# Host-side repacking of the dense weights (w_ada, w_in, w_attn_o, w_hy_o, w_out) into ring-slot tiles, with the sync queue's loads rewritten to fetch one tile by index

A Trainium2 kernel in raw Bass, reviewed for correctness before it was run.

## The reference

~~~python
import math
import jax
import jax.numpy as jnp
from jax import lax
import numpy as np
D_MODEL = 2048
BATCH = 1
SEQ = 128
DEPTH = 1
DEC_BATCH = 1
DEC_SEQ = 256
PAST_LEN = 128
GRID_W = 64
N_HEADS = 16
N_KV_HEADS = 4
HEAD_DIM = D_MODEL // N_HEADS
Q_WIDTH = N_HEADS * HEAD_DIM
KV_WIDTH = N_KV_HEADS * HEAD_DIM
HY_WIDTH = D_MODEL // 2
HY_SHORT_K = 3
HY_EMB_DIM = 33
HY_FILTER_HIDDEN = 64
HY_FAST_DECAY = 0.3
HY_SLOW_DECAY = 1.5
HY_DECAY_TARGET = 1e-2
N_BRANCH = 2
IN_WIDTH = Q_WIDTH + 2 * KV_WIDTH + 3 * HY_WIDTH + N_BRANCH * D_MODEL
N_EXPERTS = 16
EXPERT_FF = D_MODEL // 2
CAPACITY_FACTOR = 2
Q_BLOCK = 128
ROPE_THETA = 10000.0
NORM_EPS = 1e-6
kernel_name = 'hybrid_diffusion_attn_hyena_ec_step'
def rms_norm(x, g):
    xf = x.astype(jnp.float32)
    y = xf * lax.rsqrt(jnp.mean(xf * xf, axis=-1, keepdims=True) + NORM_EPS)
    return (y * g.astype(jnp.float32)).astype(x.dtype)
def modulate(x, shift, scale):
    return x * (1.0 + scale) + shift
def ada_modulation(cond, w_ada, b_ada):
    mod = jax.nn.silu(cond) @ w_ada + b_ada
    return jnp.split(mod[:, None, :], 6, axis=-1)
def axial_rope(x):
    L = x.shape[1]
    n_rows = L // GRID_W
    rows = jnp.repeat(jnp.arange(n_rows, dtype=jnp.float32), GRID_W)
    cols = jnp.tile(jnp.arange(GRID_W, dtype=jnp.float32), n_rows)
    half = HEAD_DIM // 2
    inv_freq = ROPE_THETA ** (-jnp.arange(0, half, 2, dtype=jnp.float32) / half)
    xf = x.astype(jnp.float32)
    def rot(xa, pos):
        ang = pos[:, None] * inv_freq[None, :]
        cos = jnp.cos(ang)[None, :, None, :]
        sin = jnp.sin(ang)[None, :, None, :]
        x1, x2 = jnp.split(xa, 2, axis=-1)
        return jnp.concatenate([x1 * cos - x2 * sin, x2 * cos + x1 * sin], axis=-1)
    out = jnp.concatenate([rot(xf[..., :half], rows), rot(xf[..., half:], cols)], axis=-1)
    return out.astype(x.dtype)
def blocked_attention(q, k, v):
    B, L, H, d = q.shape
    kv = k.shape[2]
    g = H // kv
    nb = L // Q_BLOCK
    qb = q.reshape(B, nb, Q_BLOCK, kv, g, d).transpose(1, 0, 2, 3, 4, 5)
    scale = d ** -0.5
    def one_block(qblk):
        s = jnp.einsum('bqkgd,bskd->bkgqs', qblk, k, preferred_element_type=jnp.float32) * scale
        p = jax.nn.softmax(s, axis=-1).astype(v.dtype)
        return jnp.einsum('bkgqs,bskd->bqkgd', p, v)
    o = lax.map(one_block, qb)
    return o.transpose(1, 0, 2, 3, 4, 5).reshape(B, L, H * d)
def centred_short_conv(u, w, b):
    L = u.shape[1]
    pad = HY_SHORT_K // 2
    up = jnp.pad(u, ((0, 0), (pad, pad), (0, 0)))
    y = b
    for i in range(HY_SHORT_K):
        y = y + up[:, i:i + L] * w[i]
    return y
def hyena_filter(L, f1_w, f1_b, sin_freq, f2_w, f2_b, f3_w):
    f32 = jnp.float32
    t = jnp.linspace(0.0, 1.0, L, dtype=f32)
    bands = (HY_EMB_DIM - 1) // 2
    w = 2.0 * math.pi * jnp.arange(L, dtype=f32) / L
    f = jnp.linspace(1e-4, bands - 1, bands, dtype=f32)
    ang = w[:, None] * f[None, :]
    z = jnp.concatenate([t[:, None], jnp.cos(ang), -jnp.sin(ang)], axis=-1)
    freq = sin_freq.astype(f32)
    h = jnp.sin(freq * (z @ f1_w.astype(f32) + f1_b.astype(f32)))
    h = jnp.sin(freq * (h @ f2_w.astype(f32) + f2_b.astype(f32)))
    h = h @ f3_w.astype(f32)
    max_decay = math.log(HY_DECAY_TARGET) / HY_FAST_DECAY
    min_decay = math.log(HY_DECAY_TARGET) / HY_SLOW_DECAY
    deltas = jnp.abs(jnp.linspace(min_decay, max_decay, HY_WIDTH, dtype=f32))
    decay = jnp.exp(-t[:, None] * deltas[None, :])
    h_fwd = h[:, :HY_WIDTH] * decay
    h_bwd = h[:, HY_WIDTH:] * decay
    return jnp.concatenate([h_fwd, jnp.zeros((1, HY_WIDTH), f32), h_bwd[1:][::-1]], axis=0)
def long_conv(u, h2, skip):
    L = u.shape[1]
    uf = jnp.fft.rfft(u.astype(jnp.float32), n=2 * L, axis=1)
    hf = jnp.fft.rfft(h2, n=2 * L, axis=0)
    y = jnp.fft.irfft(uf * hf[None], n=2 * L, axis=1)[:, :L]
    return (y + u.astype(jnp.float32) * skip.astype(jnp.float32)).astype(u.dtype)
def parallel_mixer(h, p, ctx_k, ctx_v):
    B, L, _ = h.shape
    proj = h @ p['w_in']
    o1 = Q_WIDTH
    o2 = o1 + KV_WIDTH
    o3 = o2 + KV_WIDTH
    o4 = o3 + 3 * HY_WIDTH
    q = rms_norm(proj[..., :o1].reshape(B, L, N_HEADS, HEAD_DIM), p['q_norm_g'])
    k = rms_norm(proj[..., o1:o2].reshape(B, L, N_KV_HEADS, HEAD_DIM), p['k_norm_g'])
    v = proj[..., o2:o3].reshape(B, L, N_KV_HEADS, HEAD_DIM)
    hy = proj[..., o3:o4]
    gate_attn, gate_hy = jnp.split(proj[..., o4:], N_BRANCH, axis=-1)
    if ctx_k is None:
        k_all, v_all = k, v
    else:
        q = axial_rope(q)
        k_all = jnp.concatenate([axial_rope(k), ctx_k.astype(k.dtype)], axis=1)
        v_all = jnp.concatenate([v, ctx_v.astype(v.dtype)], axis=1)
    y_attn = blocked_attention(q, k_all, v_all) @ p['w_attn_o']
    hy = centred_short_conv(hy, p['hy_conv_w'], p['hy_conv_b'])
    x0, x1, vh = jnp.split(hy, 3, axis=-1)
    filt = hyena_filter(L, p['hy_f1_w'], p['hy_f1_b'], p['hy_sin_freq'],
                        p['hy_f2_w'], p['hy_f2_b'], p['hy_f3_w'])
    z = long_conv(vh * x1, filt, p['hy_skip'])
    y_hy = (x0 * z) @ p['w_hy_o']
    merged = jax.nn.sigmoid(gate_attn) * y_attn + jax.nn.sigmoid(gate_hy) * y_hy
    return merged @ p['w_out'], k, v
def expert_choice_ffn(h, p):
    B, L, D = h.shape
    n = B * L
    cap = CAPACITY_FACTOR * n // N_EXPERTS
    xs = h.reshape(n, D)
    aff = jax.nn.softmax((xs @ p['w_router']).astype(jnp.float32), axis=-1)
    g, idx = lax.top_k(aff.T, cap)
    xe = xs[idx]
    a = jnp.einsum('ecd,edf->ecf', xe, p['w_exp_gate'])
    u = jnp.einsum('ecd,edf->ecf', xe, p['w_exp_up'])
    ye = jnp.einsum('ecf,efd->ecd', jax.nn.silu(a) * u, p['w_exp_down']) * g[..., None].astype(h.dtype)
    out = jnp.zeros((n, D), h.dtype).at[idx.reshape(-1)].add(ye.reshape(-1, D))
    return out.reshape(B, L, D)
def trunk_layer(x, mods, p, ctx_k, ctx_v):
    shift1, scale1, gate1, shift2, scale2, gate2 = mods
    h = modulate(rms_norm(x, p['g_pre_mix']), shift1, scale1)
    m, k, v = parallel_mixer(h, p, ctx_k, ctx_v)
    x = x + gate1 * rms_norm(m, p['g_post_mix'])
    h = modulate(rms_norm(x, p['g_pre_ffn']), shift2, scale2)
    f = expert_choice_ffn(h, p)
    x = x + gate2 * rms_norm(f, p['g_post_ffn'])
    return x, k, v
def setup_inputs(seed: int = 0) -> dict:
    key = jax.random.key(seed)
    ks = jax.random.split(key, 32)
    f32 = jnp.float32
    def nrm(k, shape, scale):
        return jax.random.normal(k, shape, f32) * scale
    def gain(k, shape):
        return 1.0 + 0.05 * jax.random.normal(k, shape, f32)
    D = D_MODEL
    H = HY_FILTER_HIDDEN
    return {
        'x_prompt': nrm(ks[0], (BATCH, SEQ, D), 1.0),
        'x_sample': nrm(ks[1], (DEC_BATCH, DEC_SEQ, D), 1.0),
        'cache_k_ctx': nrm(ks[2], (DEC_BATCH, DEPTH, PAST_LEN, N_KV_HEADS, HEAD_DIM), 1.0),
        'cache_v_ctx': nrm(ks[3], (DEC_BATCH, DEPTH, PAST_LEN, N_KV_HEADS, HEAD_DIM), 1.0),
        'c': nrm(ks[4], (DEC_BATCH, D), 1.0),
        'c_ctx': nrm(ks[5], (D,), 1.0),
        'w_ada': nrm(ks[6], (DEPTH, D, 6 * D), 0.2 * D ** -0.5),
        'b_ada': nrm(ks[7], (DEPTH, 6 * D), 0.02),
        'g_pre_mix': gain(ks[8], (DEPTH, D)),
        'g_post_mix': gain(ks[9], (DEPTH, D)),
        'g_pre_ffn': gain(ks[10], (DEPTH, D)),
        'g_post_ffn': gain(ks[11], (DEPTH, D)),
        'w_in': nrm(ks[12], (DEPTH, D, IN_WIDTH), D ** -0.5),
        'q_norm_g': gain(ks[13], (DEPTH, HEAD_DIM)),
        'k_norm_g': gain(ks[14], (DEPTH, HEAD_DIM)),
        'w_attn_o': nrm(ks[15], (DEPTH, Q_WIDTH, D), Q_WIDTH ** -0.5),
        'hy_conv_w': nrm(ks[16], (DEPTH, HY_SHORT_K, 3 * HY_WIDTH), HY_SHORT_K ** -0.5),
        'hy_conv_b': nrm(ks[17], (DEPTH, 3 * HY_WIDTH), 0.02),
        'hy_f1_w': nrm(ks[18], (DEPTH, HY_EMB_DIM, H), HY_EMB_DIM ** -0.5),
        'hy_f1_b': nrm(ks[19], (DEPTH, H), 0.02),
        'hy_sin_freq': gain(ks[20], (DEPTH, H)),
        'hy_f2_w': nrm(ks[21], (DEPTH, H, H), H ** -0.5),
        'hy_f2_b': nrm(ks[22], (DEPTH, H), 0.02),
        'hy_f3_w': nrm(ks[23], (DEPTH, H, 2 * HY_WIDTH), 0.02 * H ** -0.5),
        'hy_skip': nrm(ks[24], (DEPTH, HY_WIDTH), 0.5),
        'w_hy_o': nrm(ks[25], (DEPTH, HY_WIDTH, D), HY_WIDTH ** -0.5),
        'w_out': nrm(ks[26], (DEPTH, D, D), D ** -0.5),
        'w_router': nrm(ks[27], (DEPTH, D, N_EXPERTS), D ** -0.5),
        'w_exp_gate': nrm(ks[28], (DEPTH, N_EXPERTS, D, EXPERT_FF), D ** -0.5),
        'w_exp_up': nrm(ks[29], (DEPTH, N_EXPERTS, D, EXPERT_FF), D ** -0.5),
        'w_exp_down': nrm(ks[30], (DEPTH, N_EXPERTS, EXPERT_FF, D), EXPERT_FF ** -0.5),
    }
def reference(x_prompt, x_sample, cache_k_ctx, cache_v_ctx, c, c_ctx, w_ada, b_ada,
              g_pre_mix, g_post_mix, g_pre_ffn, g_post_ffn, w_in, q_norm_g, k_norm_g,
              w_attn_o, hy_conv_w, hy_conv_b, hy_f1_w, hy_f1_b, hy_sin_freq, hy_f2_w,
              hy_f2_b, hy_f3_w, hy_skip, w_hy_o, w_out, w_router, w_exp_gate, w_exp_up,
              w_exp_down):
    x = x_prompt
    y = x_sample
    new_k = []
    new_v = []
    for l in range(DEPTH):
        p = {
            'g_pre_mix': g_pre_mix[l], 'g_post_mix': g_post_mix[l],
            'g_pre_ffn': g_pre_ffn[l], 'g_post_ffn': g_post_ffn[l],
            'w_in': w_in[l], 'q_norm_g': q_norm_g[l], 'k_norm_g': k_norm_g[l],
            'w_attn_o': w_attn_o[l], 'hy_conv_w': hy_conv_w[l], 'hy_conv_b': hy_conv_b[l],
            'hy_f1_w': hy_f1_w[l], 'hy_f1_b': hy_f1_b[l], 'hy_sin_freq': hy_sin_freq[l],
            'hy_f2_w': hy_f2_w[l], 'hy_f2_b': hy_f2_b[l], 'hy_f3_w': hy_f3_w[l],
            'hy_skip': hy_skip[l], 'w_hy_o': w_hy_o[l], 'w_out': w_out[l],
            'w_router': w_router[l], 'w_exp_gate': w_exp_gate[l],
            'w_exp_up': w_exp_up[l], 'w_exp_down': w_exp_down[l],
        }
        mods_ctx = ada_modulation(c_ctx[None, :], w_ada[l], b_ada[l])
        x, k_ctx, v_ctx = trunk_layer(x, mods_ctx, p, None, None)
        new_k.append(k_ctx)
        new_v.append(v_ctx)
        mods_lat = ada_modulation(c, w_ada[l], b_ada[l])
        y, _, _ = trunk_layer(y, mods_lat, p, cache_k_ctx[:, l], cache_v_ctx[:, l])
    state_k_ctx = jnp.stack(new_k, axis=1)
    state_v_ctx = jnp.stack(new_v, axis=1)
    return (x, y, state_k_ctx, state_v_ctx)
_drawn_inputs = setup_inputs
def setup_inputs(seed=0):
    import zlib
    import numpy as np
    out = dict(_drawn_inputs(seed))
    spreads = {}
    factors = {'cache_k_ctx': 4.871,
     'cache_v_ctx': 3.754,
     'g_post_mix': 6.65,
     'g_post_ffn': 8.0,
     'q_norm_g': 8.0,
     'hy_conv_b': 8.0,
     'hy_f1_w': 3.262,
     'hy_f1_b': 8.0,
     'hy_sin_freq': 8.0,
     'hy_f2_w': 2.798,
     'hy_f2_b': 8.0,
     'hy_f3_w': 3.013}
    for name, (base, spread) in spreads.items():
        noise = np.random.default_rng([zlib.crc32(name.encode()), seed]).standard_normal(out[name].shape)
        drawn = base * np.exp(spread * noise) if base else spread * noise
        out[name] = jnp.asarray(drawn.astype(out[name].dtype))
    for name, factor in factors.items():
        out[name] = (out[name] * factor).astype(out[name].dtype)
    return out
~~~

## The kernel before

This version passed the check below.

Parts that the change does not touch are left out, as marked.

~~~python
from contextlib import ExitStack
import math
import numpy as np
import concourse.bass as bass
from concourse import mybir
F32 = mybir.dt.float32
ALU = mybir.AluOpType
ACT = mybir.ActivationFunctionType
AX_X = mybir.AxisListType.X
ds = bass.ds
P = 128
D = 2048
KT = D // P
NC_ = 512
HK = 8
TC, TL = 128, 256
T = TC + TL
TH = T // 2
MT = T // P
SEG = ((0, TC), (TC, T))
NH, NKV, HD = 16, 4, 128
GRP = NH // NKV
KVW = NKV * HD
HYW = D // 2
HYT = HYW // P
HYH = HYT // 2
PAIRS = range(2, 12)
PAST = 128
NE = 16
FF = D // 2
CAPC, CAPL = 2 * TC // NE, 2 * TL // NE
SLOTS = CAPC + CAPL
EPS = 1e-6
SCALE = HD ** -0.5
HF = 64
HE = 33
MAGIC = 1.5 * 2.0 ** 23
TWO_PI = 2.0 * math.pi
PI_A = 6.28125
PI_B = float(np.float32(np.round((TWO_PI - PI_A) * 2 ** 20) / 2 ** 20))
PI_C = float(np.float32(TWO_PI - PI_A - PI_B))
PI_IN = 3.1415925
ADA_A = 8
PIECES, RELEASES = 24, 21
NE1 = 6
NE2 = NE - NE1
SHIFT1, SCALE1, GATE1, SHIFT2, SCALE2, GATE2 = range(6)
C_COND, C_BADA, C_GPRE1, C_GPOST1, C_GPRE2, C_GPOST2, C_CW, C_CB, C_SKIP = 0, 32, 128, 144, 160, 176, 192, 264, 288
N_COLS = 296
T_ID, T_SEL2, T_SEL16, T_SLOT = 0, 128, 130, 146
N_TABS = 178
def paired(k):
    return slice(2 * P * (k // 2) + k % 2, 2 * P * (k // 2 + 1), 2)
def build(nc, x_prompt, x_sample, cache_k, cache_v, cols, w_ada, w_in, qk_g, w_attn_o, f1_w, f_vec, f2_w,
          f3_w, w_hy_o, w_out, w_router, w_gate, w_up, w_down, tabs, dft, zfeat, decay, rope,
          y_prompt, y_sample, state_k, state_v):
    ctx = ExitStack()
    with ctx:
        def sb(name, n):
            return ctx.enter_context(nc.sbuf_tensor(name, [P, n], F32))
        def sem(name):
            return ctx.enter_context(nc.semaphore(name))
        def view(t, off, *dims):
            n = int(np.prod(dims))
            v = t[:, off:off + n]
            if len(dims) == 1:
                return v
            names = "abcd"[:len(dims)]
            return v.rearrange(f"p ({' '.join(names)}) -> p {' '.join(names)}",
                               **{k: d for k, d in zip(names[1:], dims[1:])})
        ring_t = sb("ring", 4 * HK * NC_)
        RA, RB, RC = sb("RA", MT * D), sb("RB", MT * D), sb("RC", MT * D)
        RE, RF, RG = sb("RE", 2 * MT * D), sb("RF", 3072), sb("RG", 2048)
        KC = sb("KC", N_COLS + N_TABS)
        MODS = sb("MODS", 192 + 64 + 64)
        SM = sb("SM", 184)
        XX = sb("XX", 3840)
        ring = view(ring_t, 0, 4, HK, NC_)
        wide = view(ring_t, 0, 4, KT, 2 * P)
        quarters = view(ring_t, 0, 4, 4, 2 * NC_)
        pieces = view(ring_t, 0, 8, 2 * FF)
# ... lines 82 to 100 left out
        Z = view(RC, 0, 3, 2, NC_)
# ... lines 102 to 187 left out
        AT = (1, 0, 2)
        TILES = (1, 2, 0)
# ... lines 190 to 193 left out
        PS = ctx.enter_context(nc.psum_tensor("PS", [P, 8, 512], F32))
        HY_B, H0, H1, B_Q0, B_Q, B_S, B_P, B_O = ((4, 5), (2, 3)), (3, 5), (4, 2), 5, 6, (0, 1), (0, 1), 6
        B_T, B_TR1 = (0, 1, 6, 7), (4, 5, 7)
        B_DOWN = ((2, 3), (0, 1), (2, 3), (0, 1))
        A0, A1 = (3, 5), (4, 0)
        MODS_AT = 384
        Q_B = (1, 2)
        SEVEN = range(3, 6)
# ... lines 202 to 251 left out
        IN_QKV = 3 * len(PAIRS)
        IN_HEADS = IN_QKV + 2 * len(SEVEN)
        IN_GA = IN_HEADS + 5 * KT // 2
        IN_OUT = IN_GA + 4 * KT // 2
        MEAN_QK, MEAN_OUT, MEAN_ROUTER, MEAN_Y = 1, 6, 9, 10
        B_HY = ADA_A // 2
        N_QKV = 4 * (B_HY + 6)
        N_GH = N_QKV + 24
        N_GA = N_GH + 20
        N_WO = N_GA + 24
        N_EX = N_WO + 8
# ... lines 263 to 278 left out
        HEAD_UNITS = [("hyena", s_, j) for s_ in PAIRS for j in range(7)]
        HEAD_SUMS = [("hyena", s_, c_) for s_ in PAIRS for c_ in (11, 22, 12)]
# ... lines 281 to 292 left out
        N_UNITS = len(HEAD_UNITS)
# ... lines 294 to 309 left out
        def by_dve(n):
            return 8 + sum(from_ada(i) and not no_load(i) for i in range(N_QKV, n + 1))
        def qkv_at(i):
            return N_QKV + 4 * i
        QKV_ORDER = (4, 5, 0, 1, 2, 3)
        RING_A, RING_B, RING = [0, 1, 2, 3], [4, 5, 6, 7], [0, 1, 2, 3, 4, 5, 6, 7]
        SUMS, LATENT, CONTEXT, AHEAD, SELS, OUTS, FORMS = [8, 9, 10], [11], [12], [13], [14, 15], [16], [17]
        HOMES = AHEAD + RING_A + SUMS[:1] + FORMS + SUMS[1:] + LATENT + RING_B + CONTEXT + SELS + OUTS + \
# ... lines 318 to 324 left out
        def piece_sem(home):
            n = sem_of(home)
            return piece_in[n] if n < 12 else landed[n - 12]
        def before_pieces(home):
            n = sem_of(home)
            return 0 if n < 12 else arrived(N_EX + n - 16)
        def loads_of(e, q):
            mine = [g for g in range(3 * PIECES) if sem_of(home_of(*divmod(g, PIECES))) == sem_of(home_of(e, q))]
            if e >= 3:
                return len(mine) + q // 8 + 1
            g = e * PIECES + q
            other = [h for h in mine if home_of(*divmod(h, PIECES)) != home_of(e, q) and g < h < g + 3]
            return sum(h <= max([g] + other) for h in mine)
        def behind(e, q):
            g = e * PIECES + q
            for d in range(g - 1, -1, -1):
                if home_of(*divmod(d, PIECES)) == home_of(e, q):
                    return divmod(d, PIECES)
        def block(w, h, c):
            return w[h * HK * P:(h + 1) * HK * P, ds(c * NC_, NC_)].rearrange("(k p) n -> p k n", p=P)
        def columns_of(w, c, s):
            return w[:, c * NC_ + s * 2 * P:c * NC_ + (s + 1) * 2 * P].rearrange("(k p) n -> p k n", p=P)
        blk = ctx.enter_context(nc.Block())
        @blk.sync
        def _(sp):
            def turn(b, parts):
                for j, (w, h, c) in enumerate(parts):
                    if b is not None:
                        sp.wait_ge(blocks_used, b * 4 + (j - 3))
                    sp.dma_start(ring[:, j], block(w, h, c)).then_inc(landed[j], 16)
            sp.dma_start(zf[0:HE, :], zfeat).then_inc(filt_in, 16)
            sp.dma_start(f1[0:HE, :], f1_w).then_inc(filt_in, 16)
            sp.dma_start(f2[0:HF, :], f2_w).then_inc(filt_in, 16)
            sp.dma_start(fv, f_vec).then_inc(filt_in, 16)
            sp.dma_start(xn[:, 0, :], x_prompt).then_inc(x_in, 16)
            for m in range(1, MT):
                sp.dma_start(xn[:, m, :], x_sample[(m - 1) * P:m * P, :]).then_inc(xs_in[m - 1], 16)
            sp.dma_start(f3, f3_w).then_inc(f3_in, 16)
            sp.dma_start(dec[:, 0, :], decay[0]).then_inc(dec_in, 16)
            sp.dma_start(dec[:, 1:3, :], decay[1:3].rearrange("m p d -> p m d")).then_inc(dec_in, 16)
            def rows_of_first(k0, k1):
                return w_in[k0 * P:k1 * P, 6 * NC_:7 * NC_].rearrange("(k p) n -> p k n", p=P)
            for t, c in enumerate((0, 4)):
                for j in range(4):
                    if t:
                        sp.wait_ge(blocks_used, j + 1)
                    sp.dma_start(quarters[:, j], w_ada[j * NC_:(j + 1) * NC_, c * NC_:(c + 2) * NC_]
                                 .rearrange("(k p) n -> p k n", p=P)).then_inc(landed[j], 16)
            sp.wait_ge(tr1, KT)
            sp.dma_start(first_a, rows_of_first(0, 6)).then_inc(first_in, 16)
            sp.dma_start(first_b, rows_of_first(6, 8)).then_inc(first_in, 16)
            turn(2, [(w_ada, 0, 2), (w_ada, 1, 2), (w_ada, 0, 6), (w_ada, 1, 6)])
            sp.wait_ge(f_tapmm, 4 * MT)
            sp.dma_start(first_c, rows_of_first(8, 12)).then_inc(third_in, 16)
            turn(3, [(w_ada, 0, 3), (w_ada, 1, 3), (w_ada, 0, 7), (w_ada, 1, 7)])
            sp.wait_ge(blocks_used, 4 * B_HY - 2)
            sp.dma_start(ring[:, 1, 0:4, :], rows_of_first(12, 16)).then_inc(landed[1], 16)
            def hyena_pair(s):
                if s == 2:
                    sp.wait_ge(blocks_used, 4 * B_HY - 3)
                elif s == 3:
                    sp.wait_ge(blocks_used, 4 * B_HY + 2)
                else:
                    sp.wait_ge(unit, unit_at("hyena", s - 2, 6))
                sp.dma_start(wide[:, s % 2], columns_of(w_in, 6 + s // 2, s % 2)).then_inc(landed[s % 2], 16)
            def hyena_ada(b, h):
                if b == 8:
                    sp.wait_ge(blocks_used, 4 * B_HY - 1 + h)
                else:
                    sp.wait_ge(ada_used, 2 * (b - 9) + h + 1)
                sp.dma_start(ring[:, 2 + h], block(w_ada, h, b)).then_inc(landed[2 + h], 16)
            hyena_pair(2)
            hyena_ada(8, 0)
            hyena_ada(8, 1)
            hyena_pair(3)
            hyena_pair(4)
            hyena_ada(9, 0)
            hyena_pair(5)
            hyena_ada(9, 1)
            hyena_pair(6)
            hyena_ada(10, 0)
            hyena_pair(7)
            hyena_pair(8)
            hyena_ada(10, 1)
            hyena_pair(9)
            hyena_ada(11, 0)
            hyena_pair(10)
            hyena_pair(11)
            hyena_ada(11, 1)
            def slot_free(n):
                if N_QKV <= n < N_QKV + 2:
                    sp.wait_ge(unit, unit_at("hyena", 10 + n - N_QKV, 6))
                elif n < N_QKV + 4:
                    sp.wait_ge(ada_used, 7 + n - (N_QKV + 2))
                elif from_ada(n - 4):
                    sp.wait_ge(ada_used, by_dve(n - 4))
                elif n - 4 == N_WO + 6:
                    sp.wait_ge(blocks_used, by_pe(N_WO - 1) + 1)
                elif n - 4 == N_WO + 7:
                    sp.wait_ge(wo_tile, 4)
                elif by_unit(n - 4):
                    sp.wait_ge(unit, last_unit(n - 4))
                else:
                    sp.wait_ge(blocks_used, by_pe(n - 4))
            def half_block(n, w, h, c):
                slot_free(n)
                sp.dma_start(ring[:, n % 4], block(w, h, c)).then_inc(landed[n % 4], 16)
            def two_tiles(n, w, c, s):
                slot_free(n)
                sp.dma_start(wide[:, n % 4], columns_of(w, c, s)).then_inc(landed[n % 4], 16)
            def of_qkv(i, h):
                half_block(qkv_at(i) + h, w_in, h, QKV_ORDER[i])
            def of_ada(b, h):
                half_block(qkv_at(b - 12) + 2 + h, w_ada, h, b)
            of_qkv(0, 0)
            of_ada(12, 0)
            of_qkv(0, 1)
            of_ada(12, 1)
            of_qkv(1, 0)
            of_ada(13, 0)
            of_qkv(1, 1)
            of_ada(13, 1)
            of_qkv(2, 0)
            of_qkv(2, 1)
            of_ada(14, 0)
            of_qkv(3, 0)
            of_ada(14, 1)
            of_qkv(3, 1)
            of_qkv(4, 0)
            of_ada(15, 0)
            of_qkv(4, 1)
            of_ada(15, 1)
            of_qkv(5, 0)
            of_qkv(5, 1)
            for c in range(4):
                two_tiles(N_GH + 5 * c, w_in, 16 + c, 0)
                half_block(N_GH + 5 * c + 1, w_ada, 0, 16 + c)
                half_block(N_GH + 5 * c + 3, w_hy_o, 0, c)
                two_tiles(N_GH + 5 * c + 2, w_in, 16 + c, 1)
                half_block(N_GH + 5 * c + 4, w_ada, 1, 16 + c)
            for p in range(8):
                two_tiles(N_GA + 3 * p, w_in, 12 + p // 2, p % 2)
                two_tiles(N_GA + 3 * p + 1, w_attn_o, p // 2, p % 2)
                half_block(N_GA + 3 * p + 2, w_ada, p % 2, 20 + p // 2)
            def gate_piece(w, e, i):
                return w[ds(e * D + i * 2 * P, 2 * P), :].rearrange("(p k) n -> p (k n)", k=2)
            def down_piece(e, k):
                return w_down[ds(e * FF + k * P, P), :]
            def down_quarter(e, c, r):
                rows = e * FF + r * NC_
                return w_down[rows:rows + NC_, c * NC_:(c + 1) * NC_].rearrange("(k p) n -> p k n", p=P)
            def piece_free(e, q):
                if q < 14:
                    sp.wait_ge(piece_used, e * RELEASES + 2 * (q // 2 + 1))
                elif q < 16:
                    sp.wait_ge(gu_done, 2 * e + 2)
                elif q < 23:
                    sp.wait_ge(piece_used, e * RELEASES + 14 + (q - 15))
                else:
                    sp.wait_ge(down_done, 2 * e + 2)
            def load_piece(e, q, home):
                if q < 16:
# ... lines 487 to 539 left out
                        sp.wait_ge(gu_done, 2 * e + 2)
                    elif q < 38:
                        sp.wait_ge(piece_used, base + 14 + (q - q % 2 - 22))
                    elif q < 40:
                        sp.wait_ge(gu_done, 2 * e + 4)
                    elif q % 2 == 0:
                        sp.wait_ge(piece_used, base + 28 + ((q - 40) // 2 + 1))
                    else:
                        sp.wait_ge(down_done, 2 * e + ((q - 40) // 2 + 1))
                    slot = pieces[:, q % 8, :]
                    if q < 32:
                        sp.dma_start(slot, gate_piece(w_up if q % 2 else w_gate, e + q // 16, q % 16 // 2))\
                            .then_inc(piece_in[q % 8], 16)
                    else:
                        sp.dma_start(slot.rearrange("p (k n) -> p k n", k=4),
                                     down_quarter(e + q % 4 // 2, (q - 32) // 4, q % 2)).then_inc(piece_in[q % 8], 16)
            for c in range(4):
                for h in range(2):
                    half_block(N_WO + 2 * c + h, w_out, h, c)
                if c == 1:
                    sp.wait_ge(blocks_used, by_pe(N_WO - 2))
                    load_piece(0, 0, home_of(0, 0))
            first_expert()
            early_expert(1)
            early_expert(2)
            with sp.Fori(3, NE - 2) as e:
                expert(e)
            last_two()
            for m in range(MT):
                sp.wait_ge(y_ready, m + 1)
                dst = y_prompt if m == 0 else y_sample[(m - 1) * P:m * P, :]
                sp.dma_start(dst, res[:, m, :]).then_inc(out_done, 16)
            sp.wait_ge(out_done, 16 * (MT + 2))
        @blk.tensor
        def _(pe):
            mm, trp = nc.tensor.matmul, nc.tensor.transpose
            def ada(b, j):
                pe.wait_ge(landed[j], b * 16 + 16)
                for k in range(HK):
                    kk, g = j % 2 * HK + k, k % 4
                    last = mm(bank(5 if j // 2 else 7, p0=32 * g, p1=32 * g + 32), condS[:, kk, :],
                              ring[:, j, k, :], start=kk < 4, stop=kk >= KT - 4)
                last.then_inc(blocks_used, 1)
            def ada_quarter(t, j):
                pe.wait_ge(landed[j], t * 16 + 16)
                for k in range(4):
                    for half in range(2):
                        last = mm(bank(5 if half else 7, p0=32 * k, p1=32 * k + 32), condS[:, 4 * j + k, :],
                                  quarters[:, j, k, half * NC_:(half + 1) * NC_], start=j == 0, stop=j == 3)
                last.then_inc(blocks_used, 1)
            def ada_cols(c, which, n):
                pe.wait_ge(rows_copied, n + 1)
# ... lines 592 to 601 left out
            def block_in(n):
                pe.wait_ge(landed[n % 4], arrived(n))
            def first_channels(c, k0, k1):
                for k in range(k0, k1):
                    if k < 6:
# ... lines 607 to 615 left out
            def tokens(n, b0, lhs, free, free_at, done, then):
                for h in range(2):
                    block_in(n + h)
                    for m in range(MT):
# ... lines 620 to 625 left out
                        if m == MT - 1:
                            last.then_inc(blocks_used, 1)
                        elif h == 1:
                            last.then_inc(done, 1)
# ... lines 630 to 721 left out
            for c in range(4):
# ... lines 723 to 725 left out
                elif c == 2:
                    ada_columns(3)
            pe.wait_ge(landed[1], 16 * B_HY + 16)
            pe.wait_ge(hT_ready, 4)
            for c in range(4):
                last = first_channels(c, HK + 4, KT)
                if c < 3:
                    last.then_inc(hy_tile, 1)
            last.then_inc(blocks_used, 2)
            def quarter(n, h, c):
                return lambda k: wide[:, n % 4, h * HK + k, c * P:(c + 1) * P]
# ... lines 737 to 741 left out
            def hyena_units(s):
                n = s % 2
                for j in range(7):
# ... lines 745 to 751 left out
                    if j == 0:
                        pe.wait_ge(landed[n], 16 * (B_HY + s // 2 + n))
                        last = product(b, quarter(n, 0, 0), lambda k: hT[:, k, 0:TH], True)
                    elif j == 1:
# ... lines 756 to 1056 left out
            def gate_pair(p):
# ... lines 1058 to 1077 left out
                pe.wait_ge(g_added, 3 * p + 2)
                product(b0, lambda k: g_w4[:, k, :], lambda k: hT[:, HK + k, TH:T], False).then_inc(blocks_used, 1)
            def head(k):
                return qN[k // 4][:, k % 4, :, :].rearrange("p m d -> p (m d)")
            def proj_pair(p):
# ... lines 1083 to 1104 left out
                pe.wait_ge(p_added, 3 * p + 2)
                product(b0, lambda k: p_w4[:, k, :], lambda k: head(HK + k)[:, TH:T], False).then_inc(blocks_used, 1)
            ada_sums(19, to=MODS_AT)
            for p in range(KT // 2):
# ... lines 1109 to 1137 left out
            def context_half(q, h):
# ... lines 1139 to 1149 left out
                elif q == 3:
                    last.then_inc(blocks_used, 1)
            def out_units(q, j0, j1):
                n, b0, b1 = N_WO + 2 * q, 0 if q == 3 else 4, 1 if q == 3 else 5
# ... lines 1154 to 1266 left out
            def scatter(pair, i, m, t):
                if m == 0:
                    pe.wait_ge(e_yc, pair * 4 + (i + 3))
                for u in range(2):
                    n = 2 * t + u
                    pe.wait_ge(e_acc, pair * 12 + (n + 1))
                    mm(bank(4 + n % 3), s_cur[0:64 + SLOTS, m * P:(m + 1) * P],
                       ye[0:64 + SLOTS, 2 * i + u, :], start=True, stop=True).then_inc(e_sc, 1)
            def expert(e, pair=None, turn=None, at=3, rest=None, gates=False):
                first = at == 0
                def beside(t):
# ... lines 1278 to 1437 left out
        def _(act):
            A = nc.scalar.activation
            act.dma_start(col, cols).then_inc(small_in, 16)
            act.dma_start(KC[:, N_COLS:N_COLS + N_TABS], tabs).then_inc(small_in, 16)
            def squares(m):
# ... lines 1443 to 1463 left out
            act.dma_start(dft_t[:, 0:1280], dft[:, 0:1280]).then_inc(dft_in, 16)
            def rows(used, src_bank, dst):
                act.wait_ge(blocks_used, used)
                A(dst, bank(src_bank), ACT.Copy).then_inc(rows_copied, 1)
            def filter_spectrum(n):
# ... lines 1469 to 1489 left out
            def middle_tap(i):
                for j in range(4):
                    if j < 3:
                        act.wait_ge(hy_tile, i * 3 + (j + 1))
                    else:
                        act.wait_ge(blocks_used, i * 2 + (4 * B_HY + 2))
                    A(hyT[:, ds(i * 4 + j, 1), :], bank(j, T), ACT.Identity,
                      bias=col[:, ds(i * 4 + (C_CB + j), 1)],
                      scale=col[:, ds(i * 4 + (C_CW + 24 + j), 1)]).then_inc(conv_mid, 1)
            def read_units(which, p, j0, j1):
                if which == "hyena":
# ... lines 1501 to 1521 left out
            def middle_taps(s):
                act.wait_ge(unit_read, unit_at("hyena", s, 6))
                for i in range(2):
                    tile = 2 * s + i
                    act.wait_ge(unit_added, sum_at("hyena", s, 12 if i else 11))
                    A(hyT[:, tile, :], y_f[s % 2][:, i, :], ACT.Identity, bias=col[:, C_CB + tile:C_CB + tile + 1],
                      scale=col[:, C_CW + 24 + tile:C_CW + 25 + tile]).then_inc(conv_mid, 1)
            middle_tap(0)
            for s in PAIRS:
# ... lines 1531 to 1536 left out
            def evict(i, m):
                if m < MT - 1:
                    act.wait_ge(qkv_tile, 2 * i + m + 1)
                else:
                    act.wait_ge(blocks_used, by_pe(qkv_at(i) + 1))
                if i < 2:
                    A((kN, vN)[i][:, m, :], bank(m), ACT.Copy).then_inc(qkv_raw, 1)
# ... lines 1544 to 1556 left out
            def query_squares(n):
                block = n + 1
                act.wait_ge(roots, MEAN_QK + n)
                if block < 3:
                    act.wait_ge(qkv_raw, 3 * block + 3)
                else:
                    act.wait_ge(unit_added, sum_at("qkv", block, 12))
                    act.wait_ge(unit_read, unit_at("qkv", block, 6))
                for m in range(MT):
                    for h in range(4):
# ... lines 1567 to 1600 left out
            for i in SEVEN:
# ... lines 1602 to 1604 left out
                if i == 3:
                    act.wait_ge(yh_done, 8)
                    act.dma_start(kcN, cache_k).then_inc(cache_in, 16)
                    act.dma_start(vcN, cache_v).then_inc(cache_in, 16)
                elif i == 4:
                    key_copy(1, 4)
# ... lines 1611 to 1663 left out
            def gate_quarters(p):
# ... lines 1665 to 1675 left out
                A(sig_a[1], sig_a[1], ACT.Tanh, scale=0.5).then_inc(sig_ready, 1)
                act.wait_ge(blocks_used, by_pe(n))
                A(sig_a[0][:, TH:T], bank(b0, TH), ACT.Tanh, scale=0.5).then_inc(g_copied, 1)
            def proj_quarters(p):
# ... lines 1680 to 1685 left out
                A(y_a[1][:, TH:T], bank(b1, TH), ACT.Copy).then_inc(p_copied, 1)
                act.wait_ge(blocks_used, by_pe(n))
                A(y_a[0][:, TH:T], bank(b0, TH), ACT.Copy).then_inc(p_copied, 1)
            for p in range(KT // 2):
                gate_quarters(p)
                proj_quarters(p)
            act.wait_ge(mixed, 2 * KT)
            act.dma_start(res[:, 0, :], x_prompt).then_inc(xres_in, 16)
            act.dma_start(res[:, 1:3, :], x_sample.rearrange("(m p) d -> p m d", p=P)).then_inc(xres_in, 16)
            act.wait_ge(wr_zero, 1)
            for j in range(2):
                act.dma_start(wr.rearrange("p (c j) e -> p c j e", j=2)[:, :, j, 0:NE],
                              w_router.rearrange("(c p j) e -> p c j e", p=P, j=2)[:, :, j, :]).then_inc(wr_in, 16)
            def row_squares(i):
                m = TILES[i]
                act.wait_ge(res_ready, 4 * i + 4)
                A(sq_scr, res[:, m, :], ACT.Square, accum_out=ss_r[:, m:m + 1]).then_inc(sumsq_r, 1)
                act.drain()
            def columns_copy(i, parts):
                m = TILES[i]
                for c in range(parts):
# ... lines 1707 to 1757 left out
            def scatter_matrix(p):
                act.wait_ge(sg_tr, p + 1)
                A(s_cur, bank(4, T), ACT.Copy).then_inc(sc_st, 1)
            def expert(e, odd, turn=None, rest=None, first=False):
                if rest is not None:
                    for i in range(5):
# ... lines 1764 to 1823 left out
        def _(pool):
# ... lines 1825 to 1909 left out
            def pair_selection(p):
                pool.wait_ge(sg_tr, p)
                g_.tensor_copy(sel_cur, selG[:, :, ds(p, 1), :].rearrange("x m o s -> x m (o s)")).then_inc(sg_cur, 1)
            def next_inputs(e):
                pool.wait_ge(gu_done, e * 2 + 2)
# ... lines 1915 to 1948 left out
        def _(dve):
            V = nc.vector
# ... lines 1951 to 2013 left out
            for m in range(MT):
                dve.drain()
                tt(dec[:, m, :], hN[:, m, 0:HYW], hN[:, m, HYW:D], ALU.add)
                dve.drain()
                tt(hN[:, m, 0:HYW], hN[:, m, 0:HYW], hN[:, m, HYW:D], ALU.subtract).then_inc(f_sumdiff, 1)
            dve.wait_ge(tr1_a, KT // 2)
            def filter_spectrum(n):
                dve.wait_ge(f_dft, n + 1)
                V.tensor_copy(spec[:, n // 4, n // 2 % 2, NC_:2 * NC_], bank(n % 4)).then_inc(f_spec_v, 1)
            def ada_half(h, tiles, acc, k0=0, k1=HK):
                for k in range(k0, k1):
                    kk, w = h * HK + k, tiles(k)
# ... lines 2026 to 2067 left out
            def outer_taps_of(s):
                for i in range(2):
                    tile = 2 * s + i
                    dve.wait_ge(conv_mid, tile + 1)
                    for tap in range(2):
                        w = col[:, C_CW + 48 * tap + tile:C_CW + 48 * tap + tile + 1]
# ... lines 2074 to 2080 left out
                    last.then_inc(conv_free, 1)
            def ada_steps_of(b, k0, k1, acc=acc_c, before=None):
                for k in range(k0, k1):
                    h = k // HK
                    if k == 0:
                        dve.wait_ge(cols_done, b if before is None else before)
                    if k % HK == 0:
                        n = qkv_at(b - 12) + 2 + h
                        dve.wait_ge(landed[2 + h], arrived(n) if b >= 12 else 16 * (B_HY + b - 7))
                    ada_half(h, lambda i: ring[:, 2 + h, i, :], acc, k % HK, k % HK + 1)
                    if k == KT - 1:
                        ada_fold(acc)
            def hyena_steps(k0, k1):
                for k in range(k0, k1):
                    b = 8 + k // KT
                    ada_steps_of(b, k % KT, k % KT + 1, acc_b if b % 2 else acc_c, max(8, b - 1))
            def hyena_forms():
                tt(h_s1, hT[:, 0:HK, TH:T], hT[:, HK:KT, TH:T], ALU.add)
                dve.drain()
                tt(h_s2, h_s1, hT[:, 0:HK, 0:TH], ALU.subtract)
                dve.wait_ge(blocks_used, 4 * B_HY - 3)
                tt(f_s3, hT[:, 0:HK, 0:TH], hT[:, 0:HK, TH:T], ALU.subtract)
                dve.drain()
                tt(f_s4, hT[:, HK:KT, 0:TH], h_s2, ALU.subtract).then_inc(forms, 1)
            def hyena_weights(s):
                b = wide[:, s % 2]
                dve.wait_ge(landed[s % 2], 16 * (B_HY + s // 2 + s % 2))
                if s > 2:
                    dve.wait_ge(unit, unit_at("hyena", s - 1, 3))
# ... lines 2110 to 2240 left out
            def qkv_weights(i):
                n = qkv_at(i)
                wa, wb = ring[:, n % 4], ring[:, (n + 1) % 4]
                for h in range(2):
                    dve.wait_ge(landed[(n + h) % 4], arrived(n + h))
                if i > 3:
                    dve.wait_ge(unit, unit_at("qkv", i - 1, 3))
# ... lines 2248 to 2312 left out
            def read_block(b):
# ... lines 2314 to 2316 left out
                dve.drain()
            def ada_beside_heads(k0, k1):
                for k in range(k0, k1):
                    c, h, kk = k // 16, k // HK % 2, k % HK
# ... lines 2321 to 2328 left out
            STEPS = (2, 4, 4, 3, 3) + (4,) * 8 + (5, 5, 6)
            STEP_AT = [sum(STEPS[:t]) for t in range(KT + 1)]
            def in_ring(n):
                dve.wait_ge(landed[n % 4], arrived(n))
            def pair_weights(p):
                n, w = gate_at(p), early_w if p < 4 else late_w
# ... lines 2335 to 2393 left out
            def three_weights(n, w1, w2):
                dve.wait_ge(landed[n % 4], arrived(n))
                b = wide[:, n % 4]
                tt(w1, b[:, 0:HK, P:2 * P], b[:, 0:HK, 0:P], ALU.subtract)
# ... lines 2398 to 2401 left out
            def fourth_weights(n, w2, w4):
                tt(w4, wide[:, n % 4, HK:KT, 0:P], w2, ALU.subtract).then_inc(unit_weights, 1)
                dve.drain()
            def add_11(d, unit, p, b1, copied, added):
# ... lines 2406 to 2416 left out
            def merge_attn(p, j):
# ... lines 2418 to 2425 left out
                tt(mixT[:, 2 * p + j, :], mixT[:, 2 * p + j, :], sig_a[j], ALU.add).then_inc(mixed, 1)
            def ada_steps(p, k0, k1):
                n = N_GA + 3 * p + 2
                if k0 == 0:
                    dve.wait_ge(cols_done, 20 + p // 2)
                    dve.wait_ge(landed[n % 4], arrived(n))
                ada_half(p % 2, lambda k: ring[:, n % 4, k, :], acc_c, k0, k1)
                if k1 == HK and p % 2:
# ... lines 2434 to 2490 left out
            for p in range(KT // 2):
# ... lines 2492 to 2496 left out
                else:
                    dve.wait_ge(blocks_used, by_pe(n - 2))
                three_weights(n + 1, p_w1, p_w2)
                fourth_weights(n + 1, p_w2, p_w4)
# ... lines 2501 to 2508 left out
                if p < KT // 2 - 1:
                    dve.wait_ge(blocks_used, by_pe(n))
                    three_weights(n + 3, g_w1, g_w2)
                    fourth_weights(n + 3, g_w2, g_w4)
# ... lines 2513 to 2756 left out
            def products_to_columns(e, n):
                dve.wait_ge(e_htr, e * 2 + (n + 1))
                V.tensor_copy(hTe[:, 4 * n:4 * n + 4, :],
                              bank(2 + n, 4 * SLOTS).rearrange("p (k s) -> p k s", k=4)).then_inc(e_hT, 1)
            def gates(n):
                gate_rows(1, g2_rows, 2, diag2_ready, g2_bc, g2_used, n, n + 2)
            def expert(e, pair=None, with_gates=False):
# ... lines 2764 to 2832 left out
def tables():
# ... lines 2834 to 2844 left out
    for inverse in (False, True):
        for L in (TL, TC):
            for t in range(L // P):
                for m in dft(L):
                    m = m.T / L if inverse else m
                    parts.append(m[t * P:(t + 1) * P])
    dft_all = np.concatenate(parts, axis=1).astype(f32)
    def positions(L):
        t = np.linspace(0.0, 1.0, L, dtype=f32)
# ... lines 2854 to 2856 left out
        ang = (w[:, None] * f[None, :]).astype(f32)
        z = np.concatenate([t[:, None], np.cos(ang), -np.sin(ang)], axis=-1).astype(f32)
        lo, hi = math.log(1e-2) / 1.5, math.log(1e-2) / 0.3
        deltas = np.abs(np.linspace(lo, hi, HYW, dtype=f32))
        return z, np.exp(-t[:, None] * deltas[None, :]).astype(f32)
    zc, dc = positions(TC)
    zl, dl = positions(TL)
    zfeat = np.ascontiguousarray(np.concatenate([zc, zl]).T)
    decay = np.concatenate([dc, dl]).reshape(MT, P, HYW)
    half = HD // 2
    inv_freq = f32(10000.0) ** (-np.arange(0, half, 2, dtype=f32) / f32(half))
    n = np.arange(TL, dtype=f32)
    ang = np.concatenate([(np.floor(n / 64))[:, None] * inv_freq[None], (n % 64)[:, None] * inv_freq[None]], 1)
    ang = ang.astype(f32).reshape(TL, 2, 1, half // 2)
    cos = np.broadcast_to(np.cos(ang), (TL, 2, 2, half // 2))
    sin = np.concatenate([np.sin(ang), -np.sin(ang)], axis=2)
    rope = np.stack([cos.reshape(TL, HD), sin.reshape(TL, HD)], 1).reshape(2, P, 2, HD)
    rope = np.ascontiguousarray(rope.transpose(1, 0, 2, 3)).astype(f32)
    return tabs, dft_all, zfeat, decay, rope
def kernel(**inputs):
    import concourse.bacc as bacc
    from concourse.bass_utils import run_bass_kernel_spmd
    a = {k: np.asarray(v) for k, v in inputs.items()}
    def columns(v):
        return np.asarray(v).reshape(-1, P).T
    def pairs(v):
        return np.asarray(v).reshape(-1, P, 2).transpose(0, 2, 1).reshape(-1, P).T
    b_ada = a["b_ada"].reshape(-1)
    cols = np.ascontiguousarray(np.concatenate([
        columns(a["c_ctx"]), columns(a["c"]), columns(b_ada[:2 * D]), pairs(b_ada[2 * D:]), columns(a["g_pre_mix"]),
        pairs(a["g_post_mix"]), pairs(a["g_pre_ffn"]), pairs(a["g_post_ffn"]),
        columns(a["hy_conv_w"]), columns(a["hy_conv_b"]), columns(a["hy_skip"])], axis=1))
    f_vec = np.tile(np.concatenate([a["hy_f1_b"], a["hy_sin_freq"], a["hy_f2_b"]]).T, (2, 1))
    f3_w = np.concatenate([a["hy_f3_w"][0][:, :HYW], a["hy_f3_w"][0][:, HYW:]])
    tabs, dft, zfeat, decay, rope = tables()
    ins = [
        ("x_prompt", a["x_prompt"][0]), ("x_sample", a["x_sample"][0]),
        ("cache_k", a["cache_k_ctx"].reshape(PAST, KVW)), ("cache_v", a["cache_v_ctx"].reshape(PAST, KVW)),
        ("cols", cols), ("w_ada", a["w_ada"][0]), ("w_in", a["w_in"][0]),
        ("qk_g", np.concatenate([a["q_norm_g"], a["k_norm_g"]])), ("w_attn_o", a["w_attn_o"][0]),
        ("f1_w", np.tile(a["hy_f1_w"][0], (1, 2))), ("f_vec", f_vec), ("f2_w", np.tile(a["hy_f2_w"][0], (1, 2))),
        ("f3_w", f3_w),
        ("w_hy_o", a["w_hy_o"][0]), ("w_out", a["w_out"][0]), ("w_router", a["w_router"][0]),
        ("w_gate", a["w_exp_gate"].reshape(NE * D, FF)), ("w_up", a["w_exp_up"].reshape(NE * D, FF)),
        ("w_down", a["w_exp_down"].reshape(NE * FF, D)),
        ("tabs", tabs), ("dft", dft), ("zfeat", zfeat), ("decay", decay), ("rope", rope),
    ]
    outs = [("y_prompt", (TC, D)), ("y_sample", (TL, D)), ("state_k", (TC, KVW)), ("state_v", (TC, KVW))]
    nc = bacc.Bacc("TRN2", target_bir_lowering=False, num_devices=1, dynamic_dma_scratch_size=1024)
    arrays, args = {}, []
    for name, v in ins:
        arrays[f"in_{name}"] = np.ascontiguousarray(v)
        args.append(nc.dram_tensor(f"in_{name}", v.shape, F32, kind="ExternalInput").ap())
    for name, shape in outs:
        args.append(nc.dram_tensor(f"out_{name}", shape, F32, kind="ExternalOutput").ap())
    build(nc, *args)
    r = run_bass_kernel_spmd(nc, [arrays], core_ids=[0]).results[0]
    return (r["out_y_prompt"].reshape(1, TC, D), r["out_y_sample"].reshape(1, TL, D),
            r["out_state_k"].reshape(1, 1, TC, NKV, HD), r["out_state_v"].reshape(1, 1, TC, NKV, HD))
~~~

## The change

The dense weights are rearranged on the host so that each load that fills a whole ring slot finds its 128 × 4096 fp32 block stored contiguously in DRAM, already in the order of its ring slot. Each such load then moves one 16 KiB run per partition, where the old access patterns gathered runs of 1, 2 or 4 KiB. The block and column slicing helpers give way to `tile[:, n % 4]` and a tile number. The order of loads, the slots, the waits and the semaphore increments are meant to stay as they were, and the compute engines keep their `ring`, `wide` and `quarters` views.

~~~diff
--- before.py
+++ after.py
@@ -50,9 +50,9 @@
 T_ID, T_SEL2, T_SEL16, T_SLOT = 0, 128, 130, 146
 N_TABS = 178
 def paired(k):
     return slice(2 * P * (k // 2) + k % 2, 2 * P * (k // 2 + 1), 2)
-def build(nc, x_prompt, x_sample, cache_k, cache_v, cols, w_ada, w_in, qk_g, w_attn_o, f1_w, f_vec, f2_w,
+def build(nc, x_prompt, x_sample, cache_k, cache_v, cols, w_ada, w_in_first, w_in, qk_g, w_attn_o, f1_w, f_vec, f2_w,
           f3_w, w_hy_o, w_out, w_router, w_gate, w_up, w_down, tabs, dft, zfeat, decay, rope,
           y_prompt, y_sample, state_k, state_v):
     ctx = ExitStack()
     with ctx:
@@ -339,20 +339,16 @@
             g = e * PIECES + q
             for d in range(g - 1, -1, -1):
                 if home_of(*divmod(d, PIECES)) == home_of(e, q):
                     return divmod(d, PIECES)
-        def block(w, h, c):
-            return w[h * HK * P:(h + 1) * HK * P, ds(c * NC_, NC_)].rearrange("(k p) n -> p k n", p=P)
-        def columns_of(w, c, s):
-            return w[:, c * NC_ + s * 2 * P:c * NC_ + (s + 1) * 2 * P].rearrange("(k p) n -> p k n", p=P)
+        tile = view(ring_t, 0, 4, HK * NC_)
         blk = ctx.enter_context(nc.Block())
         @blk.sync
         def _(sp):
-            def turn(b, parts):
-                for j, (w, h, c) in enumerate(parts):
-                    if b is not None:
-                        sp.wait_ge(blocks_used, b * 4 + (j - 3))
-                    sp.dma_start(ring[:, j], block(w, h, c)).then_inc(landed[j], 16)
+            def turn(b):
+                for j in range(4):
+                    sp.wait_ge(blocks_used, b * 4 + (j - 3))
+                    sp.dma_start(tile[:, j], w_ada[4 * b + j]).then_inc(landed[j], 16)
             sp.dma_start(zf[0:HE, :], zfeat).then_inc(filt_in, 16)
             sp.dma_start(f1[0:HE, :], f1_w).then_inc(filt_in, 16)
             sp.dma_start(f2[0:HF, :], f2_w).then_inc(filt_in, 16)
             sp.dma_start(fv, f_vec).then_inc(filt_in, 16)
@@ -362,22 +358,21 @@
             sp.dma_start(f3, f3_w).then_inc(f3_in, 16)
             sp.dma_start(dec[:, 0, :], decay[0]).then_inc(dec_in, 16)
             sp.dma_start(dec[:, 1:3, :], decay[1:3].rearrange("m p d -> p m d")).then_inc(dec_in, 16)
             def rows_of_first(k0, k1):
-                return w_in[k0 * P:k1 * P, 6 * NC_:7 * NC_].rearrange("(k p) n -> p k n", p=P)
-            for t, c in enumerate((0, 4)):
+                return w_in_first[:, k0 * NC_:k1 * NC_].rearrange("p (k n) -> p k n", n=NC_)
+            for t in range(2):
                 for j in range(4):
                     if t:
                         sp.wait_ge(blocks_used, j + 1)
-                    sp.dma_start(quarters[:, j], w_ada[j * NC_:(j + 1) * NC_, c * NC_:(c + 2) * NC_]
-                                 .rearrange("(k p) n -> p k n", p=P)).then_inc(landed[j], 16)
+                    sp.dma_start(tile[:, j], w_ada[4 * t + j]).then_inc(landed[j], 16)
             sp.wait_ge(tr1, KT)
             sp.dma_start(first_a, rows_of_first(0, 6)).then_inc(first_in, 16)
             sp.dma_start(first_b, rows_of_first(6, 8)).then_inc(first_in, 16)
-            turn(2, [(w_ada, 0, 2), (w_ada, 1, 2), (w_ada, 0, 6), (w_ada, 1, 6)])
+            turn(2)
             sp.wait_ge(f_tapmm, 4 * MT)
             sp.dma_start(first_c, rows_of_first(8, 12)).then_inc(third_in, 16)
-            turn(3, [(w_ada, 0, 3), (w_ada, 1, 3), (w_ada, 0, 7), (w_ada, 1, 7)])
+            turn(3)
             sp.wait_ge(blocks_used, 4 * B_HY - 2)
             sp.dma_start(ring[:, 1, 0:4, :], rows_of_first(12, 16)).then_inc(landed[1], 16)
             def hyena_pair(s):
                 if s == 2:
@@ -385,15 +380,15 @@
                 elif s == 3:
                     sp.wait_ge(blocks_used, 4 * B_HY + 2)
                 else:
                     sp.wait_ge(unit, unit_at("hyena", s - 2, 6))
-                sp.dma_start(wide[:, s % 2], columns_of(w_in, 6 + s // 2, s % 2)).then_inc(landed[s % 2], 16)
+                sp.dma_start(tile[:, s % 2], w_in[12 + s - 2]).then_inc(landed[s % 2], 16)
             def hyena_ada(b, h):
                 if b == 8:
                     sp.wait_ge(blocks_used, 4 * B_HY - 1 + h)
                 else:
                     sp.wait_ge(ada_used, 2 * (b - 9) + h + 1)
-                sp.dma_start(ring[:, 2 + h], block(w_ada, h, b)).then_inc(landed[2 + h], 16)
+                sp.dma_start(tile[:, 2 + h], w_ada[2 * b + h]).then_inc(landed[2 + h], 16)
             hyena_pair(2)
             hyena_ada(8, 0)
             hyena_ada(8, 1)
             hyena_pair(3)
@@ -425,18 +420,15 @@
                 elif by_unit(n - 4):
                     sp.wait_ge(unit, last_unit(n - 4))
                 else:
                     sp.wait_ge(blocks_used, by_pe(n - 4))
-            def half_block(n, w, h, c):
+            def load_tile(n, w, i):
                 slot_free(n)
-                sp.dma_start(ring[:, n % 4], block(w, h, c)).then_inc(landed[n % 4], 16)
-            def two_tiles(n, w, c, s):
-                slot_free(n)
-                sp.dma_start(wide[:, n % 4], columns_of(w, c, s)).then_inc(landed[n % 4], 16)
+                sp.dma_start(tile[:, n % 4], w[i]).then_inc(landed[n % 4], 16)
             def of_qkv(i, h):
-                half_block(qkv_at(i) + h, w_in, h, QKV_ORDER[i])
+                load_tile(qkv_at(i) + h, w_in, 2 * QKV_ORDER[i] + h)
             def of_ada(b, h):
-                half_block(qkv_at(b - 12) + 2 + h, w_ada, h, b)
+                load_tile(qkv_at(b - 12) + 2 + h, w_ada, 2 * b + h)
             of_qkv(0, 0)
             of_ada(12, 0)
             of_qkv(0, 1)
             of_ada(12, 1)
@@ -456,17 +448,17 @@
             of_ada(15, 1)
             of_qkv(5, 0)
             of_qkv(5, 1)
             for c in range(4):
-                two_tiles(N_GH + 5 * c, w_in, 16 + c, 0)
-                half_block(N_GH + 5 * c + 1, w_ada, 0, 16 + c)
-                half_block(N_GH + 5 * c + 3, w_hy_o, 0, c)
-                two_tiles(N_GH + 5 * c + 2, w_in, 16 + c, 1)
-                half_block(N_GH + 5 * c + 4, w_ada, 1, 16 + c)
+                load_tile(N_GH + 5 * c, w_in, 30 + 2 * c)
+                load_tile(N_GH + 5 * c + 1, w_ada, 2 * (16 + c))
+                load_tile(N_GH + 5 * c + 3, w_hy_o, c)
+                load_tile(N_GH + 5 * c + 2, w_in, 30 + 2 * c + 1)
+                load_tile(N_GH + 5 * c + 4, w_ada, 2 * (16 + c) + 1)
             for p in range(8):
-                two_tiles(N_GA + 3 * p, w_in, 12 + p // 2, p % 2)
-                two_tiles(N_GA + 3 * p + 1, w_attn_o, p // 2, p % 2)
-                half_block(N_GA + 3 * p + 2, w_ada, p % 2, 20 + p // 2)
+                load_tile(N_GA + 3 * p, w_in, 22 + p)
+                load_tile(N_GA + 3 * p + 1, w_attn_o, p)
+                load_tile(N_GA + 3 * p + 2, w_ada, 40 + p)
             def gate_piece(w, e, i):
                 return w[ds(e * D + i * 2 * P, 2 * P), :].rearrange("(p k) n -> p (k n)", k=2)
             def down_piece(e, k):
                 return w_down[ds(e * FF + k * P, P), :]
@@ -554,9 +546,9 @@
                         sp.dma_start(slot.rearrange("p (k n) -> p k n", k=4),
                                      down_quarter(e + q % 4 // 2, (q - 32) // 4, q % 2)).then_inc(piece_in[q % 8], 16)
             for c in range(4):
                 for h in range(2):
-                    half_block(N_WO + 2 * c + h, w_out, h, c)
+                    load_tile(N_WO + 2 * c + h, w_out, 2 * c + h)
                 if c == 1:
                     sp.wait_ge(blocks_used, by_pe(N_WO - 2))
                     load_piece(0, 0, home_of(0, 0))
             first_expert()
@@ -2872,8 +2864,19 @@
     sin = np.concatenate([np.sin(ang), -np.sin(ang)], axis=2)
     rope = np.stack([cos.reshape(TL, HD), sin.reshape(TL, HD)], 1).reshape(2, P, 2, HD)
     rope = np.ascontiguousarray(rope.transpose(1, 0, 2, 3)).astype(f32)
     return tabs, dft_all, zfeat, decay, rope
+def tiles_of(w, row, rows, column, columns):
+    return w[row:row + rows, column:column + columns].reshape(rows // P, P, columns).transpose(1, 0, 2).reshape(P, -1)
+def half_tiles(w, blocks):
+    return np.stack([tiles_of(w, h * HK * P, HK * P, c * NC_, NC_) for c in blocks for h in range(2)])
+def ada_tiles(w):
+    quarters = [tiles_of(w, j * NC_, NC_, c * NC_, 2 * NC_) for c in (0, 4) for j in range(4)]
+    return np.concatenate([np.stack(quarters), half_tiles(w, (2, 6, 3, 7) + tuple(range(8, 24)))])
+def in_tiles(w):
+    pairs_ = [tiles_of(w, 0, D, 6 * NC_ + 2 * P * s, 2 * P) for s in PAIRS]
+    gates = [tiles_of(w, 0, D, 12 * NC_ + 2 * P * s, 2 * P) for s in range(16)]
+    return np.concatenate([half_tiles(w, range(6)), np.stack(pairs_ + gates)])
 def kernel(**inputs):
     import concourse.bacc as bacc
     from concourse.bass_utils import run_bass_kernel_spmd
     a = {k: np.asarray(v) for k, v in inputs.items()}
@@ -2891,13 +2894,15 @@
     tabs, dft, zfeat, decay, rope = tables()
     ins = [
         ("x_prompt", a["x_prompt"][0]), ("x_sample", a["x_sample"][0]),
         ("cache_k", a["cache_k_ctx"].reshape(PAST, KVW)), ("cache_v", a["cache_v_ctx"].reshape(PAST, KVW)),
-        ("cols", cols), ("w_ada", a["w_ada"][0]), ("w_in", a["w_in"][0]),
-        ("qk_g", np.concatenate([a["q_norm_g"], a["k_norm_g"]])), ("w_attn_o", a["w_attn_o"][0]),
+        ("cols", cols), ("w_ada", ada_tiles(a["w_ada"][0])),
+        ("w_in_first", tiles_of(a["w_in"][0], 0, D, 6 * NC_, NC_)), ("w_in", in_tiles(a["w_in"][0])),
+        ("qk_g", np.concatenate([a["q_norm_g"], a["k_norm_g"]])), ("w_attn_o", np.stack([tiles_of(a["w_attn_o"][0], 0, D, 2 * P * i, 2 * P) for i in range(8)])),
         ("f1_w", np.tile(a["hy_f1_w"][0], (1, 2))), ("f_vec", f_vec), ("f2_w", np.tile(a["hy_f2_w"][0], (1, 2))),
         ("f3_w", f3_w),
-        ("w_hy_o", a["w_hy_o"][0]), ("w_out", a["w_out"][0]), ("w_router", a["w_router"][0]),
+        ("w_hy_o", np.stack([tiles_of(a["w_hy_o"][0], 0, HYW, NC_ * c, NC_) for c in range(4)])),
+        ("w_out", half_tiles(a["w_out"][0], range(4))), ("w_router", a["w_router"][0]),
         ("w_gate", a["w_exp_gate"].reshape(NE * D, FF)), ("w_up", a["w_exp_up"].reshape(NE * D, FF)),
         ("w_down", a["w_exp_down"].reshape(NE * FF, D)),
         ("tabs", tabs), ("dft", dft), ("zfeat", zfeat), ("decay", decay), ("rope", rope),
     ]
~~~

## The check

The check is the build for the chip, then a run in the instruction-level simulator with its race detector on. The run must end, and the outputs must be finite and agree with the reference within bounds. The ways it can end:

A. it passes
B. a data race: two accesses to the same memory (SBUF, PSUM or DRAM) that nothing orders, a PSUM bank conflict among them
C. a semaphore race: a wait that different increments can meet, or an increment or clear that is not ordered with a wait and can change what the wait sees
D. deadlock or hang: instructions wait on each other for ever, whether the build finds the cycle, the simulator stops, or the run times out
E. NaN or inf turns up in an output or on the way
F. wrong values: finite, but they differ from the reference by more than the check allows
G. a read of memory that was never written or still holds another tile's data, or an access out of bounds
H. the build refuses the kernel: no space, an operand or instruction that the hardware rules do not allow, or a check of the builder such as low-precision accumulation
I. the chip stops the program with an error

## The review, before the run

The change touches DRAM layout and the source operands of the SP queue. The main risk is a wrong tile index or a wrong order inside a tile, which would give finite wrong values.

**Layout inside a tile.** `tiles_of` reshapes rows to `(rows // P, P, columns)`, transposes to `(P, k, n)` and flattens.
- A half block is 8 × 512, which is `ring[:, j, k, n]`.
- A column pair is 16 × 256, which is `wide[:, j, k, n]`.
- A quarter is 4 × 1024, which is `quarters[:, j, k, n]`.
- Each is 4096 elements. `view(ring_t, 0, 4, HK * NC_)` covers the same 16384 elements as the other three views, so slot boundaries agree.

**w_ada, 48 tiles.**
- Tiles 0–7 are the quarters for c = 0 and 4. The loop reads `w_ada[4 * t + j]`, in the same order.
- Tiles 8–15 are blocks 2, 6, 3, 7, two halves each. `turn(2)` reads 8..11 = (2,0), (2,1), (6,0), (6,1). `turn(3)` reads 12..15 = (3,0), (3,1), (7,0), (7,1). Both equal the old lists.
- Block b ≥ 8 sits at 16 + 2(b − 8) + h = 2b + h, as `hyena_ada`, `of_ada` and the gate-hyena loop use it.
- In the gate-attention loop, `40 + p` equals 2(20 + p//2) + p%2. The last index is 47.

**w_in, 38 tiles.**
- Tiles 0–11 are q/k/v halves, at `2 * QKV_ORDER[i] + h`.
- Pairs s = 2..11 sit at 12 + s − 2. Their column 6·512 + 256s equals the old (6 + s//2)·512 + (s%2)·256.
- Gates start at 22. The attention gate reads `22 + p`, column 6144 + 256p.
- The hyena gate reads `30 + 2 * c` and the next tile, columns 8192 + 512c and 256 further. The last index is 37.
- Block 6 is absent from `w_in` because `w_in_first` carries it.

**w_in_first.** It is (128, 8192). `rows_of_first` slices `k0*NC_:k1*NC_` and splits it to [P, k, 512], the shape the old code gave `first_a`, `first_b`, `first_c` and `ring[:, 1, 0:4, :]`.

**The others.** `w_attn_o` tile p has columns 256p. `w_hy_o` tile c has 1024 rows × 512. `w_out` is at `2 * c + h`. All match.

**Argument order.** `w_in_first` stands between `w_ada` and `w_in` in both `ins` and the signature of `build`, which is called positionally.

**Semaphores.** Every replaced DMA keeps its slot, its `landed[...]` increment of 16 and its preceding wait.
- `turn` always received a b, so dropping the `None` branch changes nothing: waits are 5..8 and 9..12 as before.
- The gate-hyena order +0, +1, +3, +2, +4 is kept.
- `arrived(n)` therefore counts the same increments.
- Faster arrival adds no race. Each slot's load still waits for its consumer through `slot_free`, `unit`, `ada_used` or `blocks_used`.

**DMA legality.** For the whole-slot loads, source and destination are both [128, 4096] fp32, with an integer index on a 3-D DRAM tensor as in `decay[0]`. The run is 16 KiB and the outer dimension is 128. The Trainium skill's DMA page (DMA: Bandwidth & Descriptors) places trouble at 65,535 descriptors per engine; this change only reduces the count. SP issues these loads in hardware, so the small `dynamic_dma_scratch_size` is not involved.

**Names.** `tile` is also assigned inside `middle_taps` and `outer_taps_of`, but those are locals of their own functions. `PAIRS`, `HK` and `NC_` are module level, so the host helpers see them.

**Numerics.** The matmuls read the same bytes from the same SBUF places in the same order.

The least trusted place is code left out of the listing. A remaining use of `block`, `columns_of` or an old 2-D weight slice there would fail at the build. Against this, every w_ada block 0–23 and every w_in column is accounted for by visible loads, and the expert pieces use only `w_gate`, `w_up` and `w_down`.

Chances: A 94%, B 1%, C 1%, D 1%, E 0.3%, F 1.2%, G 0.5%, H 0.9%, I 0.1%.

Forecast: A.

## The result

The version passed the check. It also gave the right result on a Trainium2 chip.

## Which parts matter

Each of these was run through the same check:

- the change without its part at lines 350 to 367 (from `def turn(b, parts):`) of the kernel before: was refused by the build ("IndexError: slice (Some(0), Some(768), None) for dimension 0 is out of range [0, 38] for [38, 128, 4096] /   line 2918, in kernel: build(nc, *args) /   line 345, in build: @blk.sync")

## Why

The check was passed and a chip run gave the right result. The one partial run shows one place where the kernel's loads and the host packing depend on each other.

**Order inside a tile.** The DMA now writes through `tile = view(ring_t, 0, 4, HK * NC_)`, while the engines read `ring`, `wide` and `quarters` over the same `ring_t`.
- Each view has four slots of 4096 elements: 8 × 512, 16 × 256 and 4 × 1024.
- The slots hold the right words because the host line ends in `.reshape(rows // P, P, columns).transpose(1, 0, 2).reshape(P, -1)`. That is the order p, k, n which the old `"(k p) n -> p k n"` produced.
- Without the transpose the size would still be 128 × 4096, so no shape check need object, and each partition would hold the wrong rows. That is wrong values (not run).

**Tile numbers.**
- `turn` reads `w_ada[4 * b + j]`: 8 to 11 for b = 2 and 12 to 15 for b = 3. `(2, 6, 3, 7)` in `ada_tiles` puts blocks 2, 6 and then 3, 7 there.
- Packing 2, 3, 6, 7 instead would stay in range and give wrong modulation values (not run).
- From block 8 on, 16 + 2(b − 8) + h equals `2 * b + h`.
- For `w_in`, `12 + s - 2` reaches the pairs, `22 + p` the attention gates and `30 + 2 * c` the hyena gates. Writing `12 + s` would also stay inside the 38 tiles and load the wrong columns (not run).
- The tiles cover `w_in` and `w_ada` once: the `w_in` tiles take columns 0 to 3072, 3584 to 6144 and 6144 to 10240, with `w_in_first` at 3072 to 3584, and the `w_ada` tiles take blocks 0, 1, 4, 5, then 2, 6, 3, 7, then 8 to 23. The sizes agree: 38 × 128 × 4096 plus 2048 × 512 is 2048 × 10240 for `w_in`, and 48 × 128 × 4096 is 2048 × 12288 for `w_ada`.

**Slot reuse.** Before turn 2, the wait `sp.wait_ge(blocks_used, b * 4 + (j - 3))` asks for 5 + j. Four increments come from the first round of quarters and j + 1 from the second, so slot j has been read. The other reloads keep their `slot_free`, `unit`, `ada_used` or `blocks_used` waits. One load moved ahead of its wait could overwrite a slot still being read (not run).

**Arrival counts.** Each rewritten load into a ring slot still adds 16 to the same `landed` entry.
- Before pair 3, slot 1 receives two quarters, one load from each of two turns and `rows_of_first(12, 16)`. These add to 80, which is what `pe.wait_ge(landed[1], 16 * B_HY + 16)` asks with `B_HY` = 4.
- Pair 3 makes 96, matching `16 * (B_HY + s // 2 + n)`.

**Host and kernel must change together.** The run without lines 350 to 367 brought the old `rows_of_first` back against the packed `w_in`. Its first use, `rows_of_first(0, 6)`, asks for rows 0 to 768. The build refused it: "slice (Some(0), Some(768), None) for dimension 0 is out of range [0, 38] for [38, 128, 4096]". So the new block 6 source is needed, and an out-of-range slice of this kind is caught at build.

**Not settled.** That run stops before the old `turn` is called, so it says nothing about the tile order. No run permutes tiles or drops the transpose. The correctness of each index rests on the arithmetic above and on the passing comparison. No timing is shown.

## On a chip

The result states that this version also gave the right result on a Trainium2 chip, so value correctness is not left open for that run. Loads may land at other times than in the simulator; in the printed code a dense tile is read after a `landed` wait and its slot is reloaded after a consumer wait. Whether the contiguous tiles are faster on the chip is not shown.

## The review in hindsight

The forecast was right. What decided it was treating the change as a mapping and checking it whole: the three slot views against the flat `tile` view, then every index formula against its old block and column. The order `(2, 6, 3, 7)` was compared with the old argument lists of `turn`, where an in-range slip would have been silent. The review then noted that every replaced DMA "keeps its slot, its `landed[...]` increment of 16 and its preceding wait", which is the argument against new races and hangs. For `first_a`, `first_b` and `first_c` the increments are on `first_in` and `third_in` instead, and they too are unchanged.

Its doubt, "a remaining use of `block`, `columns_of` or an old 2-D weight slice there would fail at the build", has support for the slice case. The partial run kept an old 2-D slice and was refused, and the full build shows no fatal leftover on the built path.

That `arrived(n)` "counts the same increments" was argued from unchanged slots, increments and order, which holds; the definition of `arrived` is not printed. The early literal waits could also have been counted from printed lines, such as five loads and 80 on `landed[1]`.

## What to carry to other kernels

When weights are repacked on the host into tiles fetched by index, check two mappings separately: the element order inside a tile against the view that reads it, and each tile number against the old block and column. Also list the row and column ranges of the tiles to see that the source is covered once; the total size alone does not show it, since a tile packed twice and one left out give the same sum. An old slice that no longer fits the new shape can be refused at build, as the partial run shows, but that refusal says nothing about an index that is wrong and still in range. Confirm that each replaced DMA keeps its slot, its wait and its increment, because the packing itself orders nothing.
